# A change to a kernel

A Trainium2 kernel in Tile for eight cores. Each change is traced through the code before it is run; then its result is given, and at the end why.

## The inputs

From the reference program:

~~~python
D_MODEL = 1024
BATCH = 1
SEQ = 512
DEPTH = 1
GRID_W = 64
NA_HEADS = 8
NA_HEAD_DIM = 64
NA_WIN_H_MAX = 8
NA_WIN_W = 16
NA_WIDTH = NA_HEADS * NA_HEAD_DIM
MLA_HEADS = 8
MLA_Q_RANK = 384
MLA_KV_RANK = 256
MLA_NOPE_DIM = 64
MLA_ROPE_DIM = 32
MLA_V_DIM = 64
MLA_WIDTH = MLA_HEADS * MLA_V_DIM
ROPE_BASE = 10000.0
Q_BLOCK = 128
MIX_WIDTH = NA_WIDTH + MLA_WIDTH
IN_PROJ_WIDTH = 3 * NA_WIDTH + MLA_Q_RANK + MLA_KV_RANK + MLA_ROPE_DIM
PEER_HEADS = 8
PEER_N_KEYS = 128
PEER_N_EXPERTS = PEER_N_KEYS * PEER_N_KEYS
PEER_KEY_DIM = 256
PEER_TOPK = 16
PEER_CHUNK = 128
PLE_DIM = 256
DN_ALPHA = float((2 * DEPTH) ** 0.25)
DN_BETA = float((8 * DEPTH) ** -0.25)
LN_EPS = 1e-5
kernel_name = "hybrid_na_mla_peer_deepnorm_block"
_drawn_inputs = setup_float32
def setup_float32(seed: int = 0) -> dict:
    key = jax.random.key(0)
    ks = jax.random.split(key, 24)
    f32 = jnp.float32
    nrm = lambda k, shape, sc: jax.random.normal(k, shape, f32) * sc
    D = D_MODEL
    qd = MLA_NOPE_DIM + MLA_ROPE_DIM
    return {
        "x": nrm(ks[0], (BATCH, SEQ, D), 1.0),
        "p": nrm(ks[1], (DEPTH, BATCH, SEQ, PLE_DIM), 1.0),
        "emb_ln_g": 1.0 + nrm(ks[2], (D,), 0.02),
        "emb_ln_b": nrm(ks[3], (D,), 0.02),
        "w_in": nrm(ks[4], (DEPTH, D, IN_PROJ_WIDTH), D ** -0.5),
        "mla_q_norm_g": 1.0 + nrm(ks[5], (DEPTH, MLA_Q_RANK), 0.02),
        "mla_kv_norm_g": 1.0 + nrm(ks[6], (DEPTH, MLA_KV_RANK), 0.02),
        "w_uq": nrm(ks[7], (DEPTH, MLA_Q_RANK, MLA_HEADS * qd), MLA_Q_RANK ** -0.5),
        "w_ukv": nrm(ks[8], (DEPTH, MLA_KV_RANK, MLA_HEADS * (MLA_NOPE_DIM + MLA_V_DIM)), MLA_KV_RANK ** -0.5),
        "na_rpb": nrm(ks[9], (DEPTH, NA_HEADS, 2 * NA_WIN_H_MAX - 1, 2 * NA_WIN_W - 1), 0.5),
        "w_o": nrm(ks[10], (DEPTH, MIX_WIDTH, D), MIX_WIDTH ** -0.5 * DN_BETA),
        "ln1_g": 1.0 + nrm(ks[11], (DEPTH, D), 0.02),
        "ln1_b": nrm(ks[12], (DEPTH, D), 0.02),
        "peer_w_q": nrm(ks[13], (DEPTH, D, PEER_HEADS * PEER_KEY_DIM), D ** -0.5),
        "peer_sub_keys": nrm(ks[14], (DEPTH, 2, PEER_N_KEYS, PEER_KEY_DIM // 2), (PEER_KEY_DIM // 2) ** -0.5),
        "peer_u": nrm(ks[15], (DEPTH, PEER_N_EXPERTS, D), D ** -0.5),
        "peer_v": nrm(ks[16], (DEPTH, PEER_N_EXPERTS, D), DN_BETA * PEER_HEADS ** -0.5),
        "ple_w": nrm(ks[17], (DEPTH, PLE_DIM, D), PLE_DIM ** -0.5 * DN_BETA),
        "ple_gate_w": nrm(ks[18], (DEPTH, D, D), D ** -0.5),
        "ple_gate_b": nrm(ks[19], (DEPTH, D), 0.02),
        "ln2_g": 1.0 + nrm(ks[20], (DEPTH, D), 0.02),
        "ln2_b": nrm(ks[21], (DEPTH, D), 0.02),
    }
def setup_float32(seed=0):
    import zlib
    import numpy as np
    out = dict(_drawn_inputs(seed))
    spreads = {}
    factors = {'mla_q_norm_g': 8.0,
     'mla_kv_norm_g': 8.0,
     'ple_gate_b': 28.182,
     'ln2_g': 8.746,
     'ln2_b': 8.128,
     'na_rpb': 4.672}
    for name, (base, spread) in spreads.items():
        noise = np.random.default_rng([zlib.crc32(name.encode()), seed]).standard_normal(out[name].shape)
        drawn = base * np.exp(spread * noise) if base else spread * noise
        out[name] = __import__('jax').numpy.asarray(drawn.astype(out[name].dtype))
    for name, factor in factors.items():
        out[name] = (out[name] * factor).astype(out[name].dtype)
    return out
def setup_inputs():
    return {k: jnp.asarray(v).astype(jnp.bfloat16) for k, v in setup_float32(0).items()}
~~~

## The kernel

This version passes the check below. Parts that the changes do not touch are left out, as marked.

~~~python
import ml_dtypes
import numpy as np
import concourse.bass as bass
import concourse.tile as tile
from concourse import mybir
from concourse.kernels.custom_comms.mesh import tile_mesh_allgather_device, tile_mesh_alltoall_device
BF = mybir.dt.bfloat16
HF = mybir.dt.float16
F32 = mybir.dt.float32
I32 = mybir.dt.int32
AF = mybir.ActivationFunctionType
ALU = mybir.AluOpType
AX = mybir.AxisListType
GROUPS = [list(range(8))]
ALL = ("core_a", "core_b", "hbm")
ALPHA = float(2 ** 0.25)
EPS = 1e-5
NEG = -1.0e30
AG = "R P F -> S P R F"
def input_shard_spec():
    return {
        "x": (None, ALL, None),
        "p": (None, None, ALL, None),
        "na_rpb": (None, ALL, None, None),
        "w_uq": (None, None, ALL),
        "w_ukv": (None, None, ALL),
        "peer_u": (None, ALL, None),
        "peer_v": (None, ALL, None),
    }
def _rope_tables():
    t = np.arange(512)
    row = (t // 64).astype(np.float32)
    col = (t % 64).astype(np.float32)
    inv = (10000.0 ** (-np.arange(0, 16, 2, dtype=np.float32) / 16)).astype(np.float32)
    ang = np.concatenate([row[:, None] * inv[None], col[:, None] * inv[None]], axis=-1)
    return np.cos(ang).astype(np.float32), np.sin(ang).astype(np.float32)
def _consts():
    cos, sin = _rope_tables()
# ... lines 39 to 41 left out
    scale = 96.0 ** -0.5
# ... lines 43 to 45 left out
    for j in range(31):
        z[j, 78 - j] = 1.0
    q = np.arange(64)
    start = np.clip(q - 8, 0, 48)
    k = np.arange(64)
    ok = (k[None] >= start[:, None]) & (k[None] < start[:, None] + 16)
    mask = np.where(ok, 0.0, NEG).astype(np.float32)
    code = []
    for i in range(16):
        n = 16 if i == 0 else 8 if i == 1 else 5 if i < 4 else 3 if i < 8 else 1
        code += [i * 16 + j for j in range(n)]
    return dict(
        ident=np.eye(128, dtype=np.float32).astype(ml_dtypes.bfloat16),
        cs=np.ascontiguousarray(cs.astype(np.float32)),
        krt=np.ascontiguousarray(krt.astype(np.float32)),
        z=z.astype(ml_dtypes.bfloat16),
        mask=mask,
        code=np.broadcast_to(np.array(code, np.float32), (128, 54)).copy(),
    )
def kernel(tc, ins, outs):
    nc = tc.nc
    C = {k: nc.inline_tensor(v, name="cst_" + k) for k, v in _consts().items()}
    V, S, T, P, D = nc.vector, nc.scalar, nc.tensor, nc.gpsimd, nc.sync
    PS = bass.MemoryType.PSUM
    def allgather(out, in_):
        tile_mesh_allgather_device(tc, out, in_, AG, replica_groups=GROUPS)
    def alltoall(out, in_):
        tile_mesh_alltoall_device(tc, out, in_, replica_groups=GROUPS)
    PE, DVE, ACT, SP = (mybir.EngineType.PE, mybir.EngineType.DVE, mybir.EngineType.Activation, mybir.EngineType.SP)
    with tc.manual_schedule(engines={PE, DVE, ACT, SP}):
        _body(tc, nc, ins, outs, C, V, S, T, P, D, PS, allgather, alltoall)
def _body(tc, nc, ins, outs, C, V, S, T, P, D, PS, allgather, alltoall):
    pers = tc.alloc_tile_pool(name="pers", bufs=1)
    rA = tc.alloc_tile_pool(name="rA", bufs=1)
    rB = tc.alloc_tile_pool(name="rB", bufs=1)
    rU = tc.alloc_tile_pool(name="rU", bufs=1)
    rC = tc.alloc_tile_pool(name="rC", bufs=1)
    ps = tc.alloc_tile_pool(name="ps", bufs=2, space=PS)
    xo = pers.tile([64, 1024], BF, name="xo")
    D.dma_start(out=xo[:], in_=ins["x"][0, :, :])
    ident = pers.tile([128, 128], BF, name="ident")
    S.dma_start(out=ident[:], in_=C["ident"][:])
    rpb = pers.tile([15, 31], BF, name="rpb")
    S.dma_start(out=rpb[:], in_=ins["na_rpb"][0, 0, :, :])
    zt = rC.tile([31, 128], BF, name="zt")
    S.dma_start(out=zt[:], in_=C["z"][:])
    prow = pers.tile([16, 128], BF, name="prow")
    prow2 = pers.tile([21, 128], BF, name="prow2")
    def load_rows(eng, dst, key, r0, n):
        src = ins[key]
        src = src[:] if len(src.shape) == 1 else src[0, :]
        eng.dma_start(out=dst[r0:r0 + n, :], in_=src.rearrange("(k p) -> k p", p=128))
    load_rows(S, prow, "emb_ln_g", 0, 8)
    load_rows(S, prow, "emb_ln_b", 8, 8)
    mhalf = pers.tile([64, 1], F32, name="mhalf")
    V.memset(mhalf[:], -0.5)
    warm = pers.tile([64, 1], F32, name="warm")
    S.activation(warm[:], mhalf[:], AF.Square)
    wB = rC.tile([128, 8, 672], BF, name="wB")
    for g in range(2):
        D.dma_start(out=wB[:, 4 * g:4 * g + 4, :],
                    in_=ins["w_in"][0, 512 * g:512 * g + 512, 1536:2208].rearrange("(k p) c -> p k c", p=128))
    mask = rC.tile([64, 64], F32, name="mask")
    D.dma_start(out=mask[:], in_=C["mask"][:])
    pid = nc.sync.partition_id()
    wA = rC.tile([128, 8, 192], BF, name="wA")
    for j in range(3):
        D.dma_start(out=wA[:, :, 64 * j:64 * j + 64],
                    in_=ins["w_in"][0].rearrange("(k p) c -> p k c", p=128)[:, :, bass.ds(pid * 64 + 512 * j, 64)])
    krt = pers.tile([64, 64], F32, name="krt")
    D.dma_start(out=krt[:], in_=C["krt"][bass.ds(pid * 64, 64), :])
    for key, r0, n in (("ln1_g", 0, 8), ("ln1_b", 8, 8), ("mla_q_norm_g", 16, 3), ("mla_kv_norm_g", 19, 2)):
        load_rows(D, prow2, key, r0, n)
    ones = pers.tile([1, 64], BF, name="ones")
    P.memset(ones[:], 1.0)
    kmask = pers.tile([128, 2], I32, name="kmask")
    P.memset(kmask[:, 0:1], -128)
    P.memset(kmask[:, 1:2], -256)
    kidx = pers.tile([128, 128], I32, name="kidx")
    P.iota(kidx[:], pattern=[[1, 128]], base=0, channel_multiplier=0)
    io16 = pers.tile([128, 16, 64], BF, name="io16")
    P.iota(io16[:], pattern=[[1, 16], [0, 64]], base=0, channel_multiplier=0, allow_small_or_imprecise_dtypes=True)
    io2 = pers.tile([128, 128, 2], BF, name="io2")
    P.iota(io2[:], pattern=[[1, 128], [0, 2]], base=0, channel_multiplier=0, allow_small_or_imprecise_dtypes=True)
    identh = pers.tile([128, 128], HF, name="identh")
    V.tensor_copy(identh[:], ident[:])
    def ln_stats(src, st, i):
        V.bn_stats(out=st[:, i, :], in_=src[:, 512 * i:512 * i + 512])
    def ln_apply(src, st, nm, dt):
        mv = pers.tile([64, 2], F32, name=nm + "mv")
        V.bn_aggr(out=mv[:], in_=st[:])
        rs = pers.tile([64, 1], F32, name=nm + "rs")
        V.tensor_scalar(out=rs[:], in0=mv[:, 1:2], scalar1=EPS, scalar2=None, op0=ALU.add)
        P.tensor_tensor(out=rs[:], in0=rs[:], in1=mhalf[:], op=ALU.pow)
        y = pers.tile([64, 1024], dt, name=nm + "y", tag="ly" if nm != "l1" else "l1y")
        V.tensor_scalar(out=y[:], in0=src[:], scalar1=mv[:, 0:1], scalar2=rs[:, 0:1], op0=ALU.subtract, op1=ALU.mult)
        return y
    def affine_rows(y, g, b, nm):
        o = pers.tile([64, 1024], F32, name=nm)
        P.tensor_tensor(out=o[:], in0=y[:], in1=g[:], op=ALU.mult)
        P.tensor_tensor(out=o[:], in0=o[:], in1=b[:], op=ALU.add)
        return o
    def transpose_rows(y, gcol, bcol, nm, dt):
        o = pers.tile([128, 8, 64], dt, name=nm)
        for h, (k0, k1) in enumerate(((0, 5), (5, 8))):
            pt = ps.tile([128, k1 - k0, 64], dt, name="tp")
            for k in range(k0, k1):
                T.transpose(pt[:, k - k0, :], y[:, 128 * k:128 * k + 128], (ident if dt == BF else identh)[0:64, 0:64])
            if h == 0:
                t1 = pers.tile([128, 5, 64], F32, name="t1")
                V.tensor_tensor(out=t1[:], in0=pt[:], in1=gT[:, gcol:gcol + 5].unsqueeze(2).to_broadcast([128, 5, 64]), op=ALU.mult)
                V.tensor_tensor(out=o[:, 0:5, :], in0=t1[:], in1=gT[:, bcol:bcol + 5].unsqueeze(2).to_broadcast([128, 5, 64]), op=ALU.add)
            else:
                for k in range(k0, k1):
                    S.activation(o[:, k, :], pt[:, k - k0, :], AF.Identity, scale=gT[:, gcol + k:gcol + k + 1],
                                 bias=gT[:, bcol + k:bcol + k + 1])
        return o
    est = pers.tile([64, 2, 6], F32, name="est")
    rps = ps.tile([31, 15], BF, name="tp")
    T.transpose(rps[:], rpb[:], ident[0:15, 0:15])
    rpbT = rC.tile([31, 15], BF, name="rpbT")
# ... lines 167 to 169 left out
    gT = pers.tile([128, 37], F32, name="gT")
    gps = ps.tile([128, 16], BF, name="tp")
# ... lines 172 to 175 left out
    hTa = rC.tile([128, 8, 8, 64], HF, name="hTa")
    allgather(hTa[:].rearrange("p r k t -> p r (k t)"), hTo[:].rearrange("p k t -> p (k t)"))
    zk = ps.tile([64, 288], F32, name="mm")
    zq = ps.tile([64, 384], F32, name="mm")
# ... lines 180 to 183 left out
    gps2 = ps.tile([128, 21], BF, name="tp")
# ... lines 185 to 187 left out
    for hb in range(2):
        tps = ps.tile([64, 32, 16], F32, name="ut")
# ... lines 190 to 192 left out
    wuqb = rC.tile([128, 3, 96], BF, name="wuqb")
    wukvb = rC.tile([128, 2, 128], BF, name="wukvb")
    wuq = rC.tile([128, 3, 128], HF, name="wuq")
    wukv = rC.tile([128, 2, 128], HF, name="wukv")
    cs = rC.tile([128, 512], F32, name="cs")
    wo = rC.tile([128, 8, 1024], BF, name="wo")
    def load_wo(hp, q):
        D.dma_start(out=wo[64 * hp:64 * hp + 64, 4 * q:4 * q + 4, :],
                    in_=ins["w_o"][0, 512 * hp + 256 * q:512 * hp + 256 * q + 256, :].rearrange("(r p) d -> p r d", p=64))
    V.memset(wuqb[0:1, 0, 0:1], 0.0)
    D.dma_start(out=wuqb[:], in_=ins["w_uq"][0].rearrange("(k p) c -> p k c", p=128))
    D.dma_start(out=wukvb[:], in_=ins["w_ukv"][0].rearrange("(k p) c -> p k c", p=128))
    D.dma_start(out=cs[:], in_=C["cs"][:])
    load_wo(0, 0)
    load_wo(0, 1)
    crow = rC.tile([64, 768], HF, name="crow")
    P.memset(crow[:, 640:704], 0.0)
    sq = rC.tile([64, 384], F32, name="sq")
    ss = pers.tile([64, 2], F32, name="ss")
    S.activation(sq[:, 0:256], zk[:, 0:256], AF.Square, accum_out=ss[:, 1:2])
    S.activation(sq[:], zq[:], AF.Square, accum_out=ss[:, 0:1])
    rr = pers.tile([64, 2], F32, name="rr")
    krc = rC.tile([64, 32], F32, name="krc")
    krs = rC.tile([64, 32], F32, name="krs")
# ... lines 217 to 219 left out
    V.tensor_tensor(out=krc[:], in0=zk[:, 256:288], in1=krt[:, 0:32], op=ALU.mult)
    V.tensor_tensor(out=ks2[:, :, 0], in0=kr2[:, :, 1], in1=sn2[:, :, 0], op=ALU.mult)
    V.tensor_tensor(out=ks2[:, :, 1], in0=kr2[:, :, 0], in1=sn2[:, :, 1], op=ALU.mult)
    V.tensor_scalar(out=rr[:, 1:2], in0=ss[:, 1:2], scalar1=1.0 / 256, scalar2=EPS, op0=ALU.mult, op1=ALU.add)
    V.tensor_tensor(out=crow[:, 704:768].rearrange("p (a c) -> p a c", a=2), in0=krc[:].unsqueeze(1).to_broadcast([64, 2, 32]),
                    in1=krs[:].unsqueeze(1).to_broadcast([64, 2, 32]), op=ALU.add)
    V.tensor_scalar(out=rr[:, 0:1], in0=ss[:, 0:1], scalar1=1.0 / 384, scalar2=EPS, op0=ALU.mult, op1=ALU.add)
    P.tensor_tensor(out=rr[:], in0=rr[:], in1=mhalf[:].to_broadcast([64, 2]), op=ALU.pow)
    V.tensor_scalar(out=crow[:, 384:640], in0=zk[:, 0:256], scalar1=rr[:, 1:2], scalar2=None, op0=ALU.mult)
    S.mul(crow[:, 0:384], zq[:], rr[:, 0:1])
    ctp = ps.tile([128, 6, 64], HF, name="tp")
    for k in (3, 4, 5, 0, 1, 2):
        T.transpose(ctp[:, k, :], crow[:, 128 * k:128 * k + 128], identh[0:64, 0:64])
    cTo = rC.tile([128, 6, 64], HF, name="cTo")
    V.tensor_copy(cTo[:], ctp[:])
    cTa = rC.tile([128, 8, 6, 64], HF, name="cTa")
    allgather(cTa[:].rearrange("p r k t -> p r (k t)"), cTo[:].rearrange("p k t -> p (k t)"))
    V.memset(wo[64:65, 0, 0:1], 0.0)
    TB = rC.tile([128, 1024], BF, name="TB")
# ... lines 239 to 245 left out
        V.tensor_scalar(out=wuq[:, k, 0:96], in0=wuqb[:, k, :], scalar1=gT[:, 32 + k:33 + k], scalar2=None, op0=ALU.mult)
    for k in range(2):
        V.tensor_scalar(out=wukv[:, k, :], in0=wukvb[:, k, :], scalar1=gT[:, 35 + k:36 + k], scalar2=None, op0=ALU.mult)
# ... lines 249 to 254 left out
    bc = {}
    def load_bc(key):
        bc[key] = pers.tile([64, 1024], BF, name="bc_" + key, tag="bc_" + key.replace("emb_ln", "ln2"))
        src = ins[key]
        src = src[:].unsqueeze(0) if len(src.shape) == 1 else src[0:1, :]
        D.dma_start(out=bc[key][:], in_=src.to_broadcast([64, 1024]))
    load_bc("emb_ln_g")
    load_bc("emb_ln_b")
    uT = rB.tile([128, 8, 2048], BF, name="uT", offset=0)
    uview = ins["peer_u"][0].rearrange("(e p) d -> p e d", p=128)
    un = []
    def load_u(g):
        ut = rU.tile([128, 2, 1024], BF, name="un%d" % g, offset=4096 * (g % 4))
        D.dma_start(out=ut[:], in_=uview[:, 2 * g:2 * g + 2, :])
        un.append(ut)
    for g in range(2):
        load_u(g)
    skr = pers.tile([128, 2, 128], BF, name="skr")
    D.dma_start(out=skr[:], in_=ins["peer_sub_keys"][0].rearrange("a k d -> k a d"))
    po = pers.tile([64, 256], BF, name="po")
    D.dma_start(out=po[:], in_=ins["p"][0, 0, :, :])
    gb = pers.tile([1, 1024], BF, name="gb")
    D.dma_start(out=gb[:], in_=ins["ple_gate_b"][0:1, :])
    codef = pers.tile([128, 54], F32, name="codef")
    D.dma_start(out=codef[:], in_=C["code"][:])
    wq = rA.tile([128, 8, 2048], BF, name="wq", tag="big")
    def load_wq(k):
        D.dma_start(out=wq[:, k, :], in_=ins["peer_w_q"][0, 128 * k:128 * k + 128, :])
    for k in range(4):
        load_wq(k)
    qk = ps.tile([128, 512], F32, name="mm")
    for k in range(8):
        T.matmul(qk[:], lhsT=wA[:, k, 0:128], rhs=hTa[:, :, k, :], start=(k == 0), stop=(k == 7))
    QT = [rC.tile([64, 512], HF, name="QTn"), rC.tile([128, 512], HF, name="QTm")]
    KT = [rC.tile([64, 512], HF, name="KTn"), rC.tile([128, 512], HF, name="KTm")]
    vT = rC.tile([128, 512], BF, name="vT")
    Vr = rC.tile([128, 2, 4, 64], BF, name="Vr")
    S.mul(QT[0][:], qk[0:64, :], 0.125)
    V.tensor_copy(KT[0][:], qk[64:128, :])
    vn = ps.tile([64, 512], F32, name="mm")
# ... lines 295 to 297 left out
    sums = rC.tile([128, 2, 4], F32, name="sums")
    negm = rC.tile([128, 2, 4], F32, name="negm")
    arow = rC.tile([128, 4, 128], BF, name="arow")
# ... lines 301 to 303 left out
    def score(n):
        hd, i = divmod(n, 4)
        sp = ps.tile([128, 512], F32, name="sc")
        T.matmul(sp[:], lhsT=QT[hd][:, 128 * i:128 * i + 128], rhs=KT[hd][:], start=True, stop=(hd == 1))
        if hd == 0:
            T.matmul(sp[:], lhsT=ident[:], rhs=TB[:, 64 * (7 - 2 * i):64 * (7 - 2 * i) + 512], start=False, stop=True)
        V.tensor_reduce(out=negm[:, hd, i:i + 1], in_=sp[:], axis=AX.X, op=ALU.max, negate=True)
        prt[n] = rC.tile([128, 512], BF, name="pr", bufs=3)
        S.activation(prt[n][:], sp[:], AF.Exp, bias=negm[:, hd, i:i + 1], accum_out=sums[:, hd, i:i + 1])
    def trans(n):
        tp = ps.tile([128, 4, 128], BF, name="tp")
        for kt in range(4):
            T.transpose(tp[:, kt, :], prt[n][:, 128 * kt:128 * kt + 128], ident[:])
        ptt[n] = rC.tile([128, 4, 128], BF, name="PT", bufs=3)
        if n in (1, 4, 6):
            S.copy(ptt[n][:], tp[:])
        else:
            V.tensor_copy(ptt[n][:], tp[:])
    def vrows(hd):
        vp = ps.tile([128, 4, 64], BF, name="tp")
        for kt in range(4):
            T.transpose(vp[:, kt, :], vT[64 * hd:64 * hd + 64, 128 * kt:128 * kt + 128], ident[64 * hd:64 * hd + 64, 64 * hd:64 * hd + 64])
        S.copy(Vr[:, hd, :, :], vp[:])
    def pv(n):
        hd, i = divmod(n, 4)
        if i == 0:
            ov[hd] = ps.tile([128, 4, 64], F32, name="mm")
        for kt in range(4):
            T.matmul(ov[hd][:, i, :], lhsT=ptt[n][:, kt, :], rhs=Vr[:, hd, kt, :], start=(kt == 0), stop=(kt == 3))
        if i == 3:
            V.reciprocal(sums[:, hd, :], sums[:, hd, :])
            V.tensor_tensor(out=arow[:, :, 64 * hd:64 * hd + 64], in0=ov[hd][:],
                            in1=sums[:, hd, :].unsqueeze(2).to_broadcast([128, 4, 64]), op=ALU.mult)
    def mla_proj():
        qm = ps.tile([128, 512], F32, name="mm")
        for k in range(3):
            T.matmul(qm[:], lhsT=wuq[:, k, :], rhs=cTa[:, :, k, :], start=(k == 0), stop=(k == 2))
        km = ps.tile([128, 512], F32, name="ut")
        for k in range(2):
            T.matmul(km[:], lhsT=wukv[:, k, :], rhs=cTa[:, :, 3 + k, :], start=(k == 0), stop=(k == 1))
        V.tensor_copy(KT[1][64:128, :].rearrange("p (r t) -> p r t", r=8), cTa[64:128, :, 5, :])
        V.tensor_tensor(out=QT[1][:], in0=qm[:], in1=cs[:], op=ALU.mult)
        S.copy(KT[1][0:64, :], km[0:64, :])
        S.copy(vT[64:128, :], km[64:128, :])
# ... lines 348 to 361 left out
    ap = ps.tile([128, 4, 128], BF, name="tp")
    for i in range(4):
        T.transpose(ap[:, i, :], arow[:, i, :], ident[:])
    aT = rC.tile([128, 512], BF, name="aT")
    V.tensor_copy(aT[:].rearrange("p (i t) -> p i t", i=4), ap[:])
    aR = rC.tile([128, 8, 64], BF, name="aR")
    alltoall(aR[:], aT[:].rearrange("p (s t) -> p s t", s=8))
    def utrans(e, eng):
        up = ps.tile([128, 8, 128], BF, name="ut")
        for k in range(8):
            T.transpose(up[:, k, :], un[e // 2][:, e % 2, 128 * k:128 * k + 128], ident[:])
        if eng == 0:
            V.tensor_copy(uT[:, :, 128 * e:128 * e + 128], up[:])
        else:
            S.copy(uT[:, :, 128 * e:128 * e + 128], up[:])
    skp = ps.tile([128, 2, 128], BF, name="tp")
    for a in range(2):
        T.transpose(skp[:, a, :], skr[:, a, :], ident[:])
    skT = pers.tile([128, 2, 128], BF, name="skT")
    S.copy(skT[:], skp[:])
    utrans(0, 0)
    V.memset(wq[0:1, 4, 0:1], 0.0)
    for k in range(4, 8):
        load_wq(k)
    for g in range(2, 4):
        load_u(g)
    ppp = ps.tile([128, 2, 64], BF, name="tp")
    for a in range(2):
        T.transpose(ppp[:, a, :], po[:, 128 * a:128 * a + 128], ident[0:64, 0:64])
    pT = pers.tile([128, 2, 64], BF, name="pT")
    V.tensor_scalar(out=pT[:], in0=ppp[:], scalar1=0.5, scalar2=None, op0=ALU.mult)
    for e in range(1, 3):
        utrans(e, e % 2)
    h0 = affine_rows(y0, bc["emb_ln_g"], bc["emb_ln_b"], "hrow")
    r1 = pers.tile([64, 1024], F32, name="r1")
    lst = pers.tile([64, 2, 6], F32, name="lst")
    for n in range(2):
        mx = ps.tile([64, 512], F32, name="mm")
        for r in range(8):
            T.matmul(mx[:], lhsT=aR[:, r, :], rhs=wo[:, r, 512 * n:512 * n + 512], start=(r == 0), stop=(r == 7))
        V.scalar_tensor_tensor(out=r1[:, 512 * n:512 * n + 512], in0=h0[:, 512 * n:512 * n + 512], scalar=ALPHA,
                               in1=mx[:], op0=ALU.mult, op1=ALU.add)
        ln_stats(r1, lst, n)
    utrans(3, 1)
    y1 = ln_apply(r1, lst, "l1", BF)
    h1To = transpose_rows(y1, 16, 24, "h1To", BF)
    h1Ta = pers.tile([128, 8, 8, 64], BF, name="h1Ta")
    allgather(h1Ta[:].rearrange("p r k t -> p r (k t)"), h1To[:].rearrange("p k t -> p (k t)"))
    ut4 = rU.tile([128, 2, 1024], BF, name="un4", offset=0)
    V.memset(ut4[0:1, 0, 0:1], 0.0)
    D.dma_start(out=ut4[:], in_=uview[:, 8:10, :])
    un.append(ut4)
    for g in range(5, 8):
        load_u(g)
    codei = pers.tile([128, 54], I32, name="codei")
    V.tensor_copy(codei[:], codef[:])
    qT = pers.tile([128, 16, 64], BF, name="qT")
    Sm = pers.tile([128, 4, 2, 128], F32, name="Sm")
    for b in range(2):
        qp = ps.tile([128, 8, 64], F32, name="mm")
        for c in range(8):
            h = (c // 4) * 4 + 2 * b + (c % 4) // 2
            m = 2 * h + c % 2
            for k in range(8):
                T.matmul(qp[:, c, :], lhsT=wq[:, k, 128 * m:128 * m + 128], rhs=h1To[:, k, :],
                         start=(k == 0), stop=(k == 7))
        V.tensor_copy(qT[:, 8 * b:8 * b + 8, :], qp[:])
        if b == 0:
            utrans(4, 1)
    for b in range(2):
        sp = ps.tile([128, 2, 2, 128], F32, name="mm")
        for hh in range(2):
            for s in range(2):
                for a in range(2):
                    c = hh * 4 + 2 * s + a
                    T.matmul(sp[64 * hh:64 * hh + 64, s, a, :], lhsT=qT[:, 8 * b + c, :], rhs=skT[:, a, :], start=True, stop=True)
        V.scalar_tensor_tensor(out=Sm[:, 2 * b:2 * b + 2].rearrange("p s a k -> p (s a) k").bitcast(I32),
                               in0=sp[:].rearrange("p s a k -> p (s a) k").bitcast(I32), scalar=kmask[:, 0:1],
                               in1=kidx[:].unsqueeze(1).to_broadcast([128, 4, 128]), op0=ALU.bitwise_and, op1=ALU.bitwise_or)
    rC.release()
    rD = tc.alloc_tile_pool(name="rD", bufs=1)
    for key in ("ln1_g", "ln1_b", "ln2_g", "ln2_b"):
        load_bc(key)
    h1 = affine_rows(y1, bc["ln1_g"], bc["ln1_b"], "hrow")
    plw = rD.tile([128, 2, 1024], BF, name="plw")
    D.dma_start(out=plw[:], in_=ins["ple_w"][0].rearrange("(k p) c -> p k c", p=128))
    gw = rD.tile([128, 8, 1024], BF, name="gw")
    for g in range(4):
        D.dma_start(out=gw[:, 2 * g:2 * g + 2, :],
                    in_=ins["ple_gate_w"][0, 256 * g:256 * g + 256, :].rearrange("(k p) c -> p k c", p=128))
    vt = rA.tile([128, 16, 1024], BF, name="vt", tag="big")
    for g in range(8):
        D.dma_start(out=vt[:, 2 * g:2 * g + 2, :], in_=ins["peer_v"][0].rearrange("(e p) d -> p e d", p=128)[:, 2 * g:2 * g + 2, :])
    Hs = rD.tile([128, 16, 512], BF, name="Hs")
    def ustream():
        for e in range(16):
            hp = ps.tile([128, 512], F32, name=("sc", "mm")[e % 2])
            if e < 11:
                utrans(5 + e, 1)
            for k in range(8):
                T.matmul(hp[:], lhsT=uT[:, k, 128 * e:128 * e + 128], rhs=h1Ta[:, :, k, :], start=(k == 0), stop=(k == 7))
                if k == 7:
                    S.activation(Hs[:, e, :], hp[:], AF.Gelu)
                yield
    us = ustream()
    def umm(n):
        for _ in range(n):
            next(us, None)
    umm(32)
    V1 = rD.tile([128, 4, 2, 16], F32, name="V1")
    for s in range(4):
# ... lines 473 to 478 left out
    cand = rD.tile([128, 4, 54], F32, name="cand")
    off = 0
    for i0, ni, nj in ((0, 1, 16), (1, 1, 8), (2, 2, 5), (4, 4, 3), (8, 8, 1)):
        V.tensor_tensor(out=cand[:, :, off:off + ni * nj].rearrange("p s (i j) -> p s i j", j=nj),
                        in0=V1[:, :, 0, i0:i0 + ni].unsqueeze(3).to_broadcast([128, 4, ni, nj]),
                        in1=V1[:, :, 1, 0:nj].unsqueeze(2).to_broadcast([128, 4, ni, nj]), op=ALU.add)
        off += ni * nj
    V.scalar_tensor_tensor(out=cand[:].bitcast(I32), in0=cand[:].bitcast(I32), scalar=kmask[:, 1:2],
                           in1=codei[:].unsqueeze(1).to_broadcast([128, 4, 54]), op0=ALU.bitwise_and, op1=ALU.bitwise_or)
    CV = rD.tile([128, 4, 16], F32, name="CV")
    for s in range(4):
        V.max(out=CV[:, s, 0:8], in_=cand[:, s, :])
    for s in range(4):
        V.match_replace(out=cand[:, s, :], in_to_replace=CV[:, s, 0:8], in_values=cand[:, s, :], imm_value=NEG)
    for s in range(4):
        V.max(out=CV[:, s, 8:16], in_=cand[:, s, :])
    EG = rD.tile([128, 3, 64], BF, name="EG")
    ex = rD.tile([128, 4, 16], F32, name="ex")
    V.tensor_tensor(out=ex[:], in0=CV[:], in1=CV[:, :, 0:1].to_broadcast([128, 4, 16]), op=ALU.subtract)
    S.activation(ex[:], ex[:], AF.Exp)
    umm(18)
    ki = rD.tile([128, 128], I32, name="ki")
    V.tensor_scalar(out=ki[:], in0=V1[:].rearrange("p s a i -> p (s a i)").bitcast(I32), scalar1=127, scalar2=None, op0=ALU.bitwise_and)
    kb = rD.tile([128, 4, 2, 16], BF, name="kb")
    V.tensor_copy(kb[:].rearrange("p s a i -> p (s a i)"), ki[:])
    ab = rD.tile([128, 2, 64], I32, name="ab")
    cvi = CV[:].rearrange("p s k -> p (s k)").bitcast(I32)
    V.tensor_scalar(out=ab[:, 0, :], in0=cvi, scalar1=4, scalar2=15, op0=ALU.logical_shift_right, op1=ALU.bitwise_and)
    V.tensor_scalar(out=ab[:, 1, :], in0=cvi, scalar1=15, scalar2=None, op0=ALU.bitwise_and)
    abb = rD.tile([128, 2, 64], BF, name="abb")
    V.tensor_copy(abb[:], ab[:])
    es = rD.tile([128, 4], F32, name="es")
    for a in range(2):
        oh = rD.tile([128, 16, 64], BF, name="oh")
        V.tensor_tensor(out=oh[:], in0=abb[:, a, :].unsqueeze(1).to_broadcast([128, 16, 64]), in1=io16[:], op=ALU.is_equal)
        V.tensor_tensor(out=oh[:].rearrange("p i (s k) -> p s i k", s=4), in0=oh[:].rearrange("p i (s k) -> p s i k", s=4),
                        in1=kb[:, :, a, :].unsqueeze(3).to_broadcast([128, 4, 16, 16]), op=ALU.mult)
        for w in (8, 4, 2):
            V.tensor_tensor(out=oh[:, 0:w, :], in0=oh[:, 0:w, :], in1=oh[:, w:2 * w, :], op=ALU.add)
        V.tensor_tensor(out=EG[:, a, :], in0=oh[:, 0, :], in1=oh[:, 1, :], op=ALU.add)
        if a == 0:
            V.tensor_reduce(out=es[:], in_=ex[:], axis=AX.X, op=ALU.add)
            V.reciprocal(es[:], es[:])
            V.tensor_tensor(out=EG[:, 2, :].rearrange("p (s k) -> p s k", s=4), in0=ex[:],
                            in1=es[:].unsqueeze(2).to_broadcast([128, 4, 16]), op=ALU.mult)
    ep = ps.tile([64, 3, 128], BF, name="tp")
    for a in range(3):
        T.transpose(ep[:, a, :], EG[:, a, :], ident[:])
    eT = rD.tile([128, 3, 64], BF, name="eT")
    V.tensor_copy(eT[0:64, :, :], ep[:, :, 0:64])
    V.tensor_copy(eT[64:128, :, :], ep[:, :, 64:128])
    gs = rD.tile([128, 128, 64], BF, name="gs")
    for ch in range(8):
        E1 = rD.tile([128, 4, 128, 2], BF, name="E1", bufs=3)
        E2 = rD.tile([128, 4, 128, 2], BF, name="E2", bufs=3)
        def tok(a):
            return eT[:, a, 8 * ch:8 * ch + 8].rearrange("p (c t) -> p c t", t=2).unsqueeze(2).to_broadcast([128, 4, 128, 2])
        iob = io2[:].unsqueeze(1).to_broadcast([128, 4, 128, 2])
        V.tensor_tensor(out=E2[:], in0=iob, in1=tok(1), op=ALU.is_equal)
        V.tensor_tensor(out=E1[:], in0=iob, in1=tok(0), op=ALU.is_equal)
        (P if ch in (2, 5) else V).tensor_tensor(out=E2[:], in0=E2[:], in1=tok(2), op=ALU.mult)
        umm(5)
        for b in range(2):
            gp = ps.tile([128, 4, 128], F32, name="ut")
            for t in range(4):
                tt = 4 * b + t
                T.matmul(gp[:, t, :], lhsT=E2[:, tt // 2, :, tt % 2], rhs=E1[:, tt // 2, :, tt % 2], start=True, stop=True)
            S.copy(gs[:, :, 8 * ch + 4 * b:8 * ch + 4 * b + 4].rearrange("p e t -> p t e"), gp[:])
    gr = rU.tile([128, 8, 16, 64], BF, name="gr", offset=0)
    alltoall(gr[:].rearrange("p r e t -> p r (e t)"), gs[:].rearrange("p (s e) t -> p s (e t)", s=8))
    umm(200)
    for e in range(16):
        V.tensor_tensor(out=Hs[:, e, :].rearrange("p (r t) -> p r t", r=8), in0=Hs[:, e, :].rearrange("p (r t) -> p r t", r=8),
                        in1=gr[:, :, e, :], op=ALU.mult)
    r2 = rD.tile([64, 1024], HF, name="r2")
    th = rD.tile([64, 512], F32, name="th", tag="oh")
    for n in range(2):
        gp = ps.tile([64, 512], F32, name=("mm", "tp")[n])
        for k in range(8):
            T.matmul(gp[:], lhsT=h1To[:, k, :], rhs=gw[:, k, 512 * n:512 * n + 512], start=(k == 0), stop=False)
        T.matmul(gp[:], lhsT=ones[:], rhs=gb[:, 512 * n:512 * n + 512], start=False, stop=True)
        S.activation(th[:], gp[:], AF.Tanh, scale=0.5)
        pp = ps.tile([64, 512], F32, name=("mm", "tp")[n])
        for k in range(2):
            T.matmul(pp[:], lhsT=pT[:, k, :], rhs=plw[:, k, 512 * n:512 * n + 512], start=(k == 0), stop=(k == 1))
        V.scalar_tensor_tensor(out=th[:], in0=th[:], scalar=1.0, in1=pp[:], op0=ALU.add, op1=ALU.mult)
        V.scalar_tensor_tensor(out=r2[:, 512 * n:512 * n + 512], in0=h1[:, 512 * n:512 * n + 512], scalar=ALPHA,
                               in1=th[:], op0=ALU.mult, op1=ALU.add)
    TA = 48
    TB2 = 64 - TA
    def hs(e, t0, n):
        return Hs[:, e, :].rearrange("p (r t) -> p r t", r=8)[:, :, t0:t0 + n]
    def exch(nm, n, off):
        a = rB.tile([128, 8, 4, n], BF, name="ys" + nm, offset=off)
        b = rB.tile([128, 8, 4, n], BF, name="yv" + nm, offset=off + 64 * n)
        return a, b
    def send(y):
        alltoall(y[1][:].rearrange("p r d t -> p r (d t)"), y[0][:].rearrange("p r d t -> p r (d t)"))
    ya = [exch("a0", TA, 0), exch("a1", TA, 128 * TA)]
    yb = [exch("b0", TB2, 256 * TA), exch("b1", TB2, 256 * TA + 128 * TB2)]
    yp = [ps.tile([128, 8, TA], F32, name=nm) for nm in ("sc", "sc", "ut", "ut")]
    for e in range(16):
        for d in range(4):
            T.matmul(yp[d][:], lhsT=vt[:, e, 128 * d:128 * d + 128], rhs=hs(e, 0, TA), start=(e == 0), stop=(e == 15))
    for d in range(4):
        (V.tensor_copy if d % 2 == 0 else S.copy)(ya[0][0][:, :, d, :], yp[d][:])
    send(ya[0])
    for d in range(4):
        yq = ps.tile([128, 8, TA], F32, name="mm")
        for e in range(16):
            T.matmul(yq[:], lhsT=vt[:, e, 512 + 128 * d:640 + 128 * d], rhs=hs(e, 0, TA), start=(e == 0), stop=(e == 15))
        (V.tensor_copy if d % 2 == 0 else S.copy)(ya[1][0][:, :, d, :], yq[:])
    send(ya[1])
    def part_b(h):
        yq = ps.tile([128, 4, 8, TB2], F32, name="sc")
        for d in range(4):
            for e in range(16):
                T.matmul(yq[:, d, :, :], lhsT=vt[:, e, 512 * h + 128 * d:512 * h + 128 * d + 128], rhs=hs(e, TA, TB2),
                         start=(e == 0), stop=(e == 15))
            if d % 2 == 1:
                src = yq[:, d - 1:d + 1, :, :].rearrange("p d r t -> p r d t")
                (V.tensor_copy if d == 3 else S.copy)(yb[h][0][:, :, d - 1:d + 1, :], src)
        send(yb[h])
    def reduce(y, h, t0, n, tag):
        fp = ps.tile([n, 4, 128], F32, name=tag)
        T.matmul(fp[:].rearrange("p d c -> p (d c)"), lhsT=identh[0:64, t0:t0 + n], rhs=r2[:, 512 * h:512 * h + 512], start=True, stop=False)
        for d in range(4):
            for r in range(8):
                T.matmul(fp[:, d, :], lhsT=y[:, r, d, :], rhs=ident[:], start=False, stop=(r == 7 and d == 3))
        return fp
    def ln2(fps, n, nm):
        st = pers.tile([n, 2, 6], F32, name="st" + nm)
        for h in range(2):
            V.bn_stats(out=st[:, h, :], in_=fps[h][:].rearrange("p d c -> p (d c)"))
        mv = pers.tile([n, 2], F32, name="mv" + nm)
        V.bn_aggr(out=mv[:], in_=st[:])
        rs = pers.tile([n, 1], F32, name="rs" + nm)
        V.tensor_scalar(out=rs[:], in0=mv[:, 1:2], scalar1=EPS, scalar2=None, op0=ALU.add)
        P.tensor_tensor(out=rs[:], in0=rs[:], in1=mhalf[0:n, :], op=ALU.pow)
        c = rB.tile([n, 1024], F32, name="c" + nm, offset=(20480 if nm == "a" else 24576))
        y = pers.tile([n, 1024], BF, name="y" + nm, tag="ly" if nm == "a" else "l1y")
        for h in range(2):
            V.scalar_tensor_tensor(out=c[:, 512 * h:512 * h + 512], in0=fps[h][:].rearrange("p d c -> p (d c)"), scalar=mv[:, 0:1],
                                   in1=bc["ln2_g"][0:n, 512 * h:512 * h + 512], op0=ALU.subtract, op1=ALU.mult)
        V.scalar_tensor_tensor(out=y[:], in0=c[:], scalar=rs[:, 0:1], in1=bc["ln2_b"][0:n, :], op0=ALU.mult, op1=ALU.add)
        return y
    part_b(0)
    fa = [reduce(ya[h][1], h, 0, TA, "tp") for h in range(2)]
    part_b(1)
    oy = ln2(fa, TA, "a")
    fb = [reduce(yb[h][1], h, TA, TB2, "ut") for h in range(2)]
    orow = outs[0][0].rearrange("(r t) d -> t r d", r=8)
    fina = rD.tile([TA, 8, 1024], BF, name="fina", tag="gs")
    allgather(fina[:], oy[:])
    D.dma_start(out=orow[0:TA], in_=fina[:])
    oz = ln2(fb, TB2, "b")
    finb = rD.tile([TB2, 8, 1024], BF, name="finb", tag="Hs")
    allgather(finb[:], oz[:])
    D.dma_start(out=orow[TA:64], in_=finb[:])
    ps.release()
    rD.release()
    rU.release()
    rB.release()
    rA.release()
    pers.release()
~~~

## The check

Each version is built for the chip and then run in the instruction-level simulator with its race detector on. The run must end, and the outputs must be finite and agree with the reference within bounds. A version can fail by a data race, a semaphore race, a deadlock, NaN or inf, wrong values, a read of memory that it has not written, or a refusal by the build. The simulator fills memory that was never written with NaN and refuses most reads of bytes that still belong to an earlier tile. Tile gives a tile its slot at its first write; tiles of one tag take their slots in the order in which the code first writes them, while other ready work may be reordered; a deadlock over slots is found when the kernel is built.

## Change 1, to the kernel above

~~~diff
--- before.py
+++ after.py
@@ -24,6 +24,7 @@
         "na_rpb": (None, ALL, None, None),
         "w_uq": (None, None, ALL),
         "w_ukv": (None, None, ALL),
+        "peer_w_q": (None, None, ALL),
         "peer_u": (None, ALL, None),
         "peer_v": (None, ALL, None),
     }
@@ -54,7 +55,11 @@
     for i in range(16):
         n = 16 if i == 0 else 8 if i == 1 else 5 if i < 4 else 3 if i < 8 else 1
         code += [i * 16 + j for j in range(n)]
+    sel = np.zeros((8, 128, 64), np.float32)
+    for c in range(8):
+        sel[c, (c % 2) * 64 + np.arange(64), np.arange(64)] = 1.0
     return dict(
+        sel=sel.reshape(1024, 64).astype(ml_dtypes.bfloat16),
         ident=np.eye(128, dtype=np.float32).astype(ml_dtypes.bfloat16),
         cs=np.ascontiguousarray(cs.astype(np.float32)),
         krt=np.ascontiguousarray(krt.astype(np.float32)),
@@ -114,6 +119,8 @@
                     in_=ins["w_in"][0].rearrange("(k p) c -> p k c", p=128)[:, :, bass.ds(pid * 64 + 512 * j, 64)])
     krt = pers.tile([64, 64], F32, name="krt")
     D.dma_start(out=krt[:], in_=C["krt"][bass.ds(pid * 64, 64), :])
+    sel = pers.tile([128, 64], BF, name="sel")
+    D.dma_start(out=sel[:], in_=C["sel"][bass.ds(pid * 128, 128), :])
     for key, r0, n in (("ln1_g", 0, 8), ("ln1_b", 8, 8), ("mla_q_norm_g", 16, 3), ("mla_kv_norm_g", 19, 2)):
         load_rows(D, prow2, key, r0, n)
     ones = pers.tile([1, 64], BF, name="ones")
@@ -264,11 +271,9 @@
     uview = ins["peer_u"][0].rearrange("(e p) d -> p e d", p=128)
     un = []
     def load_u(g):
-        ut = rU.tile([128, 2, 1024], BF, name="un%d" % g, offset=4096 * (g % 4))
+        ut = rA.tile([128, 2, 1024], BF, name="un%d" % g, offset=4096 * g)
         D.dma_start(out=ut[:], in_=uview[:, 2 * g:2 * g + 2, :])
         un.append(ut)
-    for g in range(2):
-        load_u(g)
     skr = pers.tile([128, 2, 128], BF, name="skr")
     D.dma_start(out=skr[:], in_=ins["peer_sub_keys"][0].rearrange("a k d -> k a d"))
     po = pers.tile([64, 256], BF, name="po")
@@ -277,11 +282,10 @@
     D.dma_start(out=gb[:], in_=ins["ple_gate_b"][0:1, :])
     codef = pers.tile([128, 54], F32, name="codef")
     D.dma_start(out=codef[:], in_=C["code"][:])
-    wq = rA.tile([128, 8, 2048], BF, name="wq", tag="big")
-    def load_wq(k):
-        D.dma_start(out=wq[:, k, :], in_=ins["peer_w_q"][0, 128 * k:128 * k + 128, :])
-    for k in range(4):
-        load_wq(k)
+    wq = pers.tile([128, 8, 256], BF, name="wq")
+    D.dma_start(out=wq[:], in_=ins["peer_w_q"][0].rearrange("(k p) c -> p k c", p=128))
+    for g in range(4):
+        load_u(g)
     qk = ps.tile([128, 512], F32, name="mm")
     for k in range(8):
         T.matmul(qk[:], lhsT=wA[:, k, 0:128], rhs=hTa[:, :, k, :], start=(k == 0), stop=(k == 7))
@@ -380,10 +384,11 @@
     skT = pers.tile([128, 2, 128], BF, name="skT")
     S.copy(skT[:], skp[:])
     utrans(0, 0)
-    V.memset(wq[0:1, 4, 0:1], 0.0)
-    for k in range(4, 8):
-        load_wq(k)
-    for g in range(2, 4):
+    ut4 = rA.tile([128, 2, 1024], BF, name="un4", offset=4096 * 4)
+    V.memset(ut4[0:1, 0, 0:1], 0.0)
+    D.dma_start(out=ut4[:], in_=uview[:, 8:10, :])
+    un.append(ut4)
+    for g in range(5, 8):
         load_u(g)
     ppp = ps.tile([128, 2, 64], BF, name="tp")
     for a in range(2):
@@ -402,62 +407,53 @@
         V.scalar_tensor_tensor(out=r1[:, 512 * n:512 * n + 512], in0=h0[:, 512 * n:512 * n + 512], scalar=ALPHA,
                                in1=mx[:], op0=ALU.mult, op1=ALU.add)
         ln_stats(r1, lst, n)
-    utrans(3, 1)
+    for e in range(3, 7):
+        utrans(e, 1)
     y1 = ln_apply(r1, lst, "l1", BF)
     h1To = transpose_rows(y1, 16, 24, "h1To", BF)
     h1Ta = pers.tile([128, 8, 8, 64], BF, name="h1Ta")
     allgather(h1Ta[:].rearrange("p r k t -> p r (k t)"), h1To[:].rearrange("p k t -> p (k t)"))
-    ut4 = rU.tile([128, 2, 1024], BF, name="un4", offset=0)
-    V.memset(ut4[0:1, 0, 0:1], 0.0)
-    D.dma_start(out=ut4[:], in_=uview[:, 8:10, :])
-    un.append(ut4)
-    for g in range(5, 8):
-        load_u(g)
     codei = pers.tile([128, 54], I32, name="codei")
     V.tensor_copy(codei[:], codef[:])
-    qT = pers.tile([128, 16, 64], BF, name="qT")
+    plw = pers.tile([128, 2, 1024], BF, name="plw")
+    V.memset(plw[0:1, 0, 0:1], 0.0)
+    D.dma_start(out=plw[:], in_=ins["ple_w"][0].rearrange("(k p) c -> p k c", p=128))
+    for e in range(7, 16):
+        utrans(e, 0 if e % 5 in (0, 2, 4) else 1)
+    qT = pers.tile([128, 2, 512], BF, name="qT")
     Sm = pers.tile([128, 4, 2, 128], F32, name="Sm")
-    for b in range(2):
-        qp = ps.tile([128, 8, 64], F32, name="mm")
-        for c in range(8):
-            h = (c // 4) * 4 + 2 * b + (c % 4) // 2
-            m = 2 * h + c % 2
-            for k in range(8):
-                T.matmul(qp[:, c, :], lhsT=wq[:, k, 128 * m:128 * m + 128], rhs=h1To[:, k, :],
-                         start=(k == 0), stop=(k == 7))
-        V.tensor_copy(qT[:, 8 * b:8 * b + 8, :], qp[:])
-        if b == 0:
-            utrans(4, 1)
+    for a in range(2):
+        qp = ps.tile([128, 512], F32, name="mm")
+        for k in range(8):
+            T.matmul(qp[:], lhsT=wq[:, k, 128 * a:128 * a + 128], rhs=h1Ta[:, :, k, :], start=(k == 0), stop=(k == 7))
+        S.copy(qT[:, a, :], qp[:])
     for b in range(2):
         sp = ps.tile([128, 2, 2, 128], F32, name="mm")
-        for hh in range(2):
-            for s in range(2):
-                for a in range(2):
-                    c = hh * 4 + 2 * s + a
-                    T.matmul(sp[64 * hh:64 * hh + 64, s, a, :], lhsT=qT[:, 8 * b + c, :], rhs=skT[:, a, :], start=True, stop=True)
+        for i in range(2):
+            for a in range(2):
+                T.matmul(sp[:, i, a, :], lhsT=qT[:, a, 256 * b + 128 * i:256 * b + 128 * i + 128], rhs=skT[:, a, :], start=True, stop=True)
         V.scalar_tensor_tensor(out=Sm[:, 2 * b:2 * b + 2].rearrange("p s a k -> p (s a) k").bitcast(I32),
                                in0=sp[:].rearrange("p s a k -> p (s a) k").bitcast(I32), scalar=kmask[:, 0:1],
                                in1=kidx[:].unsqueeze(1).to_broadcast([128, 4, 128]), op0=ALU.bitwise_and, op1=ALU.bitwise_or)
     rC.release()
     rD = tc.alloc_tile_pool(name="rD", bufs=1)
-    for key in ("ln1_g", "ln1_b", "ln2_g", "ln2_b"):
-        load_bc(key)
-    h1 = affine_rows(y1, bc["ln1_g"], bc["ln1_b"], "hrow")
-    plw = rD.tile([128, 2, 1024], BF, name="plw")
-    D.dma_start(out=plw[:], in_=ins["ple_w"][0].rearrange("(k p) c -> p k c", p=128))
     gw = rD.tile([128, 8, 1024], BF, name="gw")
     for g in range(4):
         D.dma_start(out=gw[:, 2 * g:2 * g + 2, :],
                     in_=ins["ple_gate_w"][0, 256 * g:256 * g + 256, :].rearrange("(k p) c -> p k c", p=128))
-    vt = rA.tile([128, 16, 1024], BF, name="vt", tag="big")
+    for key in ("ln2_g", "ln2_b"):
+        load_bc(key)
+    vts = []
     for g in range(8):
-        D.dma_start(out=vt[:, 2 * g:2 * g + 2, :], in_=ins["peer_v"][0].rearrange("(e p) d -> p e d", p=128)[:, 2 * g:2 * g + 2, :])
+        vg = rA.tile([128, 2, 1024], BF, name="vt%d" % g, offset=4096 * g)
+        D.dma_start(out=vg[:], in_=ins["peer_v"][0].rearrange("(e p) d -> p e d", p=128)[:, 2 * g:2 * g + 2, :])
+        vts.append(vg)
+    def vw(e, d):
+        return vts[e // 2][:, e % 2, 128 * d:128 * d + 128]
     Hs = rD.tile([128, 16, 512], BF, name="Hs")
     def ustream():
         for e in range(16):
             hp = ps.tile([128, 512], F32, name=("sc", "mm")[e % 2])
-            if e < 11:
-                utrans(5 + e, 1)
             for k in range(8):
                 T.matmul(hp[:], lhsT=uT[:, k, 128 * e:128 * e + 128], rhs=h1Ta[:, :, k, :], start=(k == 0), stop=(k == 7))
                 if k == 7:
@@ -492,7 +488,7 @@
         V.match_replace(out=cand[:, s, :], in_to_replace=CV[:, s, 0:8], in_values=cand[:, s, :], imm_value=NEG)
     for s in range(4):
         V.max(out=CV[:, s, 8:16], in_=cand[:, s, :])
-    EG = rD.tile([128, 3, 64], BF, name="EG")
+    EG = rD.tile([128, 4, 2, 3, 16], BF, name="EG")
     ex = rD.tile([128, 4, 16], F32, name="ex")
     V.tensor_tensor(out=ex[:], in0=CV[:], in1=CV[:, :, 0:1].to_broadcast([128, 4, 16]), op=ALU.subtract)
     S.activation(ex[:], ex[:], AF.Exp)
@@ -515,18 +511,23 @@
                         in1=kb[:, :, a, :].unsqueeze(3).to_broadcast([128, 4, 16, 16]), op=ALU.mult)
         for w in (8, 4, 2):
             V.tensor_tensor(out=oh[:, 0:w, :], in0=oh[:, 0:w, :], in1=oh[:, w:2 * w, :], op=ALU.add)
-        V.tensor_tensor(out=EG[:, a, :], in0=oh[:, 0, :], in1=oh[:, 1, :], op=ALU.add)
+        V.tensor_tensor(out=EG[:, :, :, a, :], in0=oh[:, 0, :].rearrange("p (s k) -> p s k", s=4).unsqueeze(2).to_broadcast([128, 4, 2, 16]),
+                        in1=oh[:, 1, :].rearrange("p (s k) -> p s k", s=4).unsqueeze(2).to_broadcast([128, 4, 2, 16]), op=ALU.add)
         if a == 0:
             V.tensor_reduce(out=es[:], in_=ex[:], axis=AX.X, op=ALU.add)
             V.reciprocal(es[:], es[:])
-            V.tensor_tensor(out=EG[:, 2, :].rearrange("p (s k) -> p s k", s=4), in0=ex[:],
-                            in1=es[:].unsqueeze(2).to_broadcast([128, 4, 16]), op=ALU.mult)
-    ep = ps.tile([64, 3, 128], BF, name="tp")
+            for u in range(2):
+                V.tensor_tensor(out=EG[:, :, u, 2, :], in0=ex[:], in1=es[:].unsqueeze(2).to_broadcast([128, 4, 16]), op=ALU.mult)
+    er = rD.tile([128, 8, 48], BF, name="er")
+    alltoall(er[:], EG[:].rearrange("p s u a r -> p (s u) (a r)"))
+    erc = rD.tile([128, 3, 8, 16], BF, name="erc")
+    V.tensor_copy(erc[:], er[:].rearrange("p h (a r) -> p a h r", a=3))
+    umm(10)
+    ep = ps.tile([128, 3, 64], F32, name="tp")
     for a in range(3):
-        T.transpose(ep[:, a, :], EG[:, a, :], ident[:])
+        T.matmul(ep[:, a, :], lhsT=erc[:, a, :, :].rearrange("p h r -> p (h r)"), rhs=sel[:], start=True, stop=True)
     eT = rD.tile([128, 3, 64], BF, name="eT")
-    V.tensor_copy(eT[0:64, :, :], ep[:, :, 0:64])
-    V.tensor_copy(eT[64:128, :, :], ep[:, :, 64:128])
+    V.tensor_copy(eT[:], ep[:])
     gs = rD.tile([128, 128, 64], BF, name="gs")
     for ch in range(8):
         E1 = rD.tile([128, 4, 128, 2], BF, name="E1", bufs=3)
@@ -550,20 +551,20 @@
     for e in range(16):
         V.tensor_tensor(out=Hs[:, e, :].rearrange("p (r t) -> p r t", r=8), in0=Hs[:, e, :].rearrange("p (r t) -> p r t", r=8),
                         in1=gr[:, :, e, :], op=ALU.mult)
-    r2 = rD.tile([64, 1024], HF, name="r2")
-    th = rD.tile([64, 512], F32, name="th", tag="oh")
-    for n in range(2):
-        gp = ps.tile([64, 512], F32, name=("mm", "tp")[n])
+    gp = ps.tile([128, 8, 64], F32, name="tp")
+    pp = ps.tile([128, 8, 64], F32, name="tp")
+    for d in range(8):
         for k in range(8):
-            T.matmul(gp[:], lhsT=h1To[:, k, :], rhs=gw[:, k, 512 * n:512 * n + 512], start=(k == 0), stop=False)
-        T.matmul(gp[:], lhsT=ones[:], rhs=gb[:, 512 * n:512 * n + 512], start=False, stop=True)
-        S.activation(th[:], gp[:], AF.Tanh, scale=0.5)
-        pp = ps.tile([64, 512], F32, name=("mm", "tp")[n])
+            T.matmul(gp[:, d, :], lhsT=gw[:, k, 128 * d:128 * d + 128], rhs=h1To[:, k, :], start=(k == 0), stop=False)
+        T.matmul(gp[:, d, :], lhsT=gb[:, 128 * d:128 * d + 128], rhs=ones[:], start=False, stop=True)
+    for d in range(8):
         for k in range(2):
-            T.matmul(pp[:], lhsT=pT[:, k, :], rhs=plw[:, k, 512 * n:512 * n + 512], start=(k == 0), stop=(k == 1))
-        V.scalar_tensor_tensor(out=th[:], in0=th[:], scalar=1.0, in1=pp[:], op0=ALU.add, op1=ALU.mult)
-        V.scalar_tensor_tensor(out=r2[:, 512 * n:512 * n + 512], in0=h1[:, 512 * n:512 * n + 512], scalar=ALPHA,
-                               in1=th[:], op0=ALU.mult, op1=ALU.add)
+            T.matmul(pp[:, d, :], lhsT=plw[:, k, 128 * d:128 * d + 128], rhs=pT[:, k, :], start=(k == 0), stop=(k == 1))
+    th = rD.tile([128, 8, 64], F32, name="th", tag="oh")
+    r2 = rD.tile([128, 8, 64], F32, name="r2")
+    S.activation(th[:], gp[:], AF.Tanh, scale=0.5)
+    V.scalar_tensor_tensor(out=th[:], in0=th[:], scalar=1.0, in1=pp[:], op0=ALU.add, op1=ALU.mult)
+    V.scalar_tensor_tensor(out=r2[:], in0=h1To[:], scalar=ALPHA, in1=th[:], op0=ALU.mult, op1=ALU.add)
     TA = 48
     TB2 = 64 - TA
     def hs(e, t0, n):
@@ -579,32 +580,44 @@
     yp = [ps.tile([128, 8, TA], F32, name=nm) for nm in ("sc", "sc", "ut", "ut")]
     for e in range(16):
         for d in range(4):
-            T.matmul(yp[d][:], lhsT=vt[:, e, 128 * d:128 * d + 128], rhs=hs(e, 0, TA), start=(e == 0), stop=(e == 15))
+            T.matmul(yp[d][:], lhsT=vw(e, d), rhs=hs(e, 0, TA), start=(e == 0), stop=(e == 15))
     for d in range(4):
         (V.tensor_copy if d % 2 == 0 else S.copy)(ya[0][0][:, :, d, :], yp[d][:])
     send(ya[0])
     for d in range(4):
         yq = ps.tile([128, 8, TA], F32, name="mm")
         for e in range(16):
-            T.matmul(yq[:], lhsT=vt[:, e, 512 + 128 * d:640 + 128 * d], rhs=hs(e, 0, TA), start=(e == 0), stop=(e == 15))
+            T.matmul(yq[:], lhsT=vw(e, 4 + d), rhs=hs(e, 0, TA), start=(e == 0), stop=(e == 15))
         (V.tensor_copy if d % 2 == 0 else S.copy)(ya[1][0][:, :, d, :], yq[:])
     send(ya[1])
     def part_b(h):
         yq = ps.tile([128, 4, 8, TB2], F32, name="sc")
         for d in range(4):
             for e in range(16):
-                T.matmul(yq[:, d, :, :], lhsT=vt[:, e, 512 * h + 128 * d:512 * h + 128 * d + 128], rhs=hs(e, TA, TB2),
+                T.matmul(yq[:, d, :, :], lhsT=vw(e, 4 * h + d), rhs=hs(e, TA, TB2),
                          start=(e == 0), stop=(e == 15))
             if d % 2 == 1:
                 src = yq[:, d - 1:d + 1, :, :].rearrange("p d r t -> p r d t")
-                (V.tensor_copy if d == 3 else S.copy)(yb[h][0][:, :, d - 1:d + 1, :], src)
+                S.copy(yb[h][0][:, :, d - 1:d + 1, :], src)
         send(yb[h])
-    def reduce(y, h, t0, n, tag):
+    red = rD.tile([128, 4096], F32, name="red", tag="gw")
+    redo = [0]
+    def sums4(y, h, t0, n):
+        def part(w):
+            o = redo[0]
+            redo[0] += w * 4 * n
+            return red[:, o:o + w * 4 * n].rearrange("p (r d t) -> p r d t", r=w, d=4)
+        t4, t2, t1 = part(4), part(2), part(1)
+        V.tensor_tensor(out=t4, in0=y[:, 0:4], in1=y[:, 4:8], op=ALU.add)
+        V.tensor_tensor(out=t2, in0=t4[:, 0:2], in1=t4[:, 2:4], op=ALU.add)
+        V.tensor_tensor(out=t1, in0=t2[:, 0:1], in1=t2[:, 1:2], op=ALU.add)
+        t = rD.tile([128, 4, n], HF, name="ts%d" % n, bufs=2)
+        V.tensor_tensor(out=t[:], in0=t1[:, 0], in1=r2[:, 4 * h:4 * h + 4, t0:t0 + n], op=ALU.add)
+        return t
+    def rows(t, n, tag):
         fp = ps.tile([n, 4, 128], F32, name=tag)
-        T.matmul(fp[:].rearrange("p d c -> p (d c)"), lhsT=identh[0:64, t0:t0 + n], rhs=r2[:, 512 * h:512 * h + 512], start=True, stop=False)
         for d in range(4):
-            for r in range(8):
-                T.matmul(fp[:, d, :], lhsT=y[:, r, d, :], rhs=ident[:], start=False, stop=(r == 7 and d == 3))
+            T.matmul(fp[:, d, :], lhsT=t[:, d, :], rhs=identh[:], start=True, stop=True)
         return fp
     def ln2(fps, n, nm):
         st = pers.tile([n, 2, 6], F32, name="st" + nm)
@@ -622,12 +635,16 @@
                                    in1=bc["ln2_g"][0:n, 512 * h:512 * h + 512], op0=ALU.subtract, op1=ALU.mult)
         V.scalar_tensor_tensor(out=y[:], in0=c[:], scalar=rs[:, 0:1], in1=bc["ln2_b"][0:n, :], op0=ALU.mult, op1=ALU.add)
         return y
+    orow = outs[0][0].rearrange("(r t) d -> t r d", r=8)
+    ta0 = sums4(ya[0][1], 0, 0, TA)
     part_b(0)
-    fa = [reduce(ya[h][1], h, 0, TA, "tp") for h in range(2)]
+    ta1 = sums4(ya[1][1], 1, 0, TA)
+    fa = [rows(ta0, TA, "tp"), rows(ta1, TA, "tp")]
     part_b(1)
     oy = ln2(fa, TA, "a")
-    fb = [reduce(yb[h][1], h, TA, TB2, "ut") for h in range(2)]
-    orow = outs[0][0].rearrange("(r t) d -> t r d", r=8)
+    tb0 = sums4(yb[0][1], 0, TA, TB2)
+    tb1 = sums4(yb[1][1], 1, TA, TB2)
+    fb = [rows(tb0, TB2, "ut"), rows(tb1, TB2, "ut")]
     fina = rD.tile([TA, 8, 1024], BF, name="fina", tag="gs")
     allgather(fina[:], oy[:])
     D.dma_start(out=orow[0:TA], in_=fina[:])
~~~

### Trace

1. Hunks in order.
- Spec and `_consts`: `peer_w_q` sharded on axis 2; new constant `sel` [1024,64].
- `sel` in `pers`, loaded on SP at `pid * 128`.
- `load_u` moves from `rU` (16 KiB, four offsets) to `rA` (eight offsets of 4096).
- `wq` becomes [128,8,256] in `pers`; `un4` and loads 5 to 7 move earlier.
- `utrans` 3 to 15 run before the query; `plw` moves to `pers`.
- `qT`, `sp`: all 512 tokens, one head per core.
- ln1 rows and `h1` go; `vt` becomes eight tiles in `rA`.
- `EG`, `er`, `erc`, `ep`, `eT`: a new alltoall and a selecting matmul.
- Gate block transposed; `gp` and `pp` on tag `tp`; `r2` becomes [128,8,64] F32.
- `reduce` becomes `sums4` plus `rows`; `red` on tag `gw`; `part_b` copies all go to ScalarE.

2. Does the shard give a whole head? 2048 / 8 = 256 columns is one head of `PEER_KEY_DIM`; half `a` is `wq[:, k, 128 * a:128 * a + 128]`. The load `"(k p) c -> p k c"` fills [128,8,256]. For k = 0, 3, 7, `rhs=h1Ta[:, :, k, :]` is [128,8,64], so `qp` is [128,512], one 2048-byte bank. Column 64r + t is token 64r + t. This agrees.

3. Scores: for b = 0, i = 0 the columns are 0..127; b = 0, i = 1 gives 128..255; b = 1, i = 1 gives 384..511. Thus `Sm[:, s]` with s = 2b + i holds token 128s + p. Each `sp` is 4 × 128 × 4 = 2048 bytes. Its `start=True` groups are single and sequential; per the Trainium skill's PSUM page, a starting matmul clears written bits, not data, so finished neighbours survive.

4. Does the exchange deliver the right tokens? `EG[p, s, u, a, k]` becomes destination 2s + u, payload 48. Core 0 gets s = 0; core 5 gets s = 2; core 7 gets s = 3, and the core's 64 tokens are partitions 64(j % 2) onward of that tile. `sel[c, (c % 2) * 64 + np.arange(64), np.arange(64)] = 1.0` picks exactly these. `er[:, h, (a r)]` comes from head h, and `erc` reorders it to a, h, r. The matmul gives `ep[(h r), t]`, so `eT` is 128 head-slots by 64 tokens. One-hot products in fp32 reproduce the bf16 values exactly. The former `eT` also had 8 × 16 rows, and the `gs` sum over them ignores head order.

5. Is all of `EG` written before the alltoall? a = 0 and 1 write both u through the broadcast; index 2 is written inside `if a == 0` for u = 0 and 1. All 4·2·3·16 = 384 elements are covered. The output view has three free dimensions with a unit inner step. These are SBUF operands, legal for VectorE.

6. `un` list: 0..3 are appended by the loop, then `ut4`, then 5, 6, 7. `utrans(0)` reads un[0], `utrans(7)` un[3], `utrans(8)` un[4], `utrans(15)` un[7]. Offsets 0, 16384 and 28672 do not overlap. `V.memset(ut4[0:1, 0, 0:1], 0.0)` precedes its DMA, a tracked overwrite. All fit in 32768 bytes.

7. `vt0` to `vt7` reuse the offsets of un0 to un7. Could SP wait for ever? The transposes, 7 to 15 included, stand earlier on PE than any use of `vt`, and their un loads precede the `vt` DMAs on SP. The waits point backward only. `uT` is complete before `ustream`; removing `utrans(5 + e, 1)` leaves no missing column, since 0, 1..2, 3..6, 7..15 make sixteen.

8. `umm`: 32 + 18 + 10 + 8·5 = 100 of 128 steps, and `umm(200)` finishes. At step 60, e = 7 is half done in an `mm` slot. No other `mm` tile is allocated until `yq`, after the end. `ep` takes `tp`, the chunk `gp` takes `ut`. No slot cycle appears.

9. Gate: `gp[:, d, :]` is [128,64] with channels on partitions: eight k matmuls, then `gb` [1,128] by `ones` [1,64]. Groups run d after d, so none is open when another starts. `gp` and `pp` occupy the two `tp` slots; `ep` has been read by `V.tensor_copy(eT[:], ep[:])`. `plw` keeps the contraction with `pT`, which still holds the 0.5. `r2[p, d, t]` uses `h1To[p, d, t]`, the same layout. Is bf16 `h1To` instead of F32 `h1` too coarse? It adds about 2^-9 relative rounding before a normalisation whose output is bf16, comparable with roundings already there.

10. `red`: `gw` and `red` are each 16384 bytes. `sums4` takes 7·4·48 = 1344 twice and 7·4·16 = 448 twice, 3584 of 4096 floats, disjoint. Its first write is by VectorE after the `gp` matmuls read `gw`; the slot reuse orders that. Trees: t4 = y[0:4] + y[4:8], then t2, t1, then plus `r2[:, 4h:4h+4, t0:t0+n]`. All eight ranks are added once. `rows` forms `t[:, d, :]ᵀ` times `identh`, [n,128] at each d, both operands HF.

11. Tail order: `ta0` on VectorE waits for exchange a0; `part_b(0)` copies only on ScalarE, so VectorE's wait cannot stop it. `ta1` follows `send(ya[1])`. PE runs part_b(0), `rows` fa, part_b(1), `rows` fb. `fa` uses two `tp` slots freed by the gate's readers; `fb` two `ut` slots freed by the `yp` copies. `ts48` and `ts16` have two slots each. Every core runs the same exchanges in order. This closes without a cycle.

12. Space: visible `pers`, 32-byte padded, is about 54080 bytes; `rA`, `rB`, `rU` are 32768 + 32768 + 16384 = 81920. `rD` is: gw, Hs and gs 49152; E1, E2 12288; oh and r2 4096; V1, cand, CV, ex 1888; EG, er, erc 2304; ki, kb, ab, abb, es 1568; eT 384; ts 1024; in all 72704. `rC` visible is about 71072. The larger total is 208704 of about 208 KiB (the skill's SBUF page). That leaves about 4,100 bytes, and lines 473 to 478 and parts of `rC` are omitted. The change adds 4224 to `pers` (wq, plw, sel, less two ln1 rows). The printed tiles fit; an unseen tile cannot be counted.

13. `load_bc` for `ln2_g` reuses the `emb_ln_g` tag after `h0` reads it; the ln1 rows have no reader left. `hrow` now has one tile. `sel` follows the definition of `pid` and is read only after its DMA.

14. Weighing: no definite fault was met. The riskiest new access is the head-to-token alltoall, closed by `alltoall(er[:], EG[:].rearrange("p s u a r -> p (s u) (a r)"))` with the `sel` parity. Space is the remaining uncertainty. The forecast is that the version passes.

Verdict before the run: it passes the check (chance of passing: 80 in 100).

### Result

The version passed the check.

## Why change 1 passed

A near version read memory that it had not written, or went out of bounds:

~~~text
concourse.bass_interp.WorkerFailure: Worker process crashed during simulation: 1 (exit code 1), 2 (exit code 1), 3 (exit code 1), 4 (exit code 1), 5 (exit code 1), 6 (exit code 1), 7 (exit code 1), 8 (exit code 1)
Worker 1 raised RuntimeError: Attempt to read data for sbuf tensor uT_357 (id: 51) accessed memory that's uninitialized
(The other workers' errors are in this exception's `raised`, and on stderr.)
~~~

From that version to this one:

~~~diff
--- before.py
+++ after.py
@@ -408,5 +408,5 @@
                                in1=mx[:], op0=ALU.mult, op1=ALU.add)
         ln_stats(r1, lst, n)
-    for e in range(4, 7):
+    for e in range(3, 7):
         utrans(e, 1)
     y1 = ln_apply(r1, lst, "l1", BF)
~~~

The place that the near version breaks is the fill of `uT`. The change removes `utrans(3, 1)`, `utrans(4, 1)` and the `utrans(5 + e, 1)` that ran inside `ustream`, so every block must be written by the listed calls: `utrans(0, 0)`, `range(1, 3)`, `range(3, 7)` and `range(7, 16)`. That is 1 + 2 + 4 + 9 = 16 blocks of 128 columns, or 2048, the width of `uT`.

`for e in range(3, 7):` keeps this right. The near version has `range(4, 7)`, the only line that differs, so block 3, columns 384 to 511, has no writer. `ustream` reads it as `lhsT=uT[:, k, 128 * e:128 * e + 128]` at e = 3, which are steps 25 to 32, inside `umm(32)`. The message fits: a read of `uT_357` "accessed memory that's uninitialized". It does not name the columns; block 3 is the place, since the one line that differs leaves that block, and no other, unwritten.

The deciding rule is the checker's, shown by the message: bytes that no instruction wrote may not be read by an ordinary matmul. `uT` is one tile, so writing the other fifteen blocks does not cover this one. The kernel before the change wrote block 3 with `utrans(3, 1)`.

On a chip. No chip run of this version is shown, and a pass in the simulator leaves that open.

The trace in hindsight. Step 7 decided it: its list "0, 1..2, 3..6, 7..15 make sixteen" is the coverage that the near version lacks. Step 14 ranked the head-to-token alltoall as riskiest, while the near failure lay in `uT`. The recounted sums stand: 54080, 81920 and 72704 bytes make 208704, which leaves about 4,100 of about 208 KiB; `red` uses 3584 of 4096 floats; the `umm` calls before the last make 100 of 128 steps. The result settles step 12's doubt over omitted tiles: the build found room. It also settles step 9's precision question within the check's bounds. Step 12 rested in part on left-out lines.

To carry over. When a change splits or moves the calls that fill one tile block by block, list the index ranges of all remaining calls and check that they cover every block the later loop reads.
